# A change to a kernel

A Trainium2 kernel in Tile. Each change is traced through the code before it is run; then its result is given, and at the end why.

## The inputs

From the reference program:

~~~python
D_MODEL = 1024
BATCH = 1
SEQ = 256
DEPTH = 1
HEAD_DIM = 64
SWA_HEADS = 4
SWA_KV_HEADS = 2
SWA_WINDOW = 128
SWA_BLOCK = 128
MOBA_HEADS = 4
MOBA_BLOCK = 256
MOBA_TOPK = 3
MOBA_QCHUNK = 64
DN_HEADS = 4
DN_HEAD_DIM = 128
DN_CONV = 4
DN_CHUNK = 64
D_FF = 2816
FFN_CONV = 3
NORM_EPS = 1e-6
NEG_INF = -1e30
SWA_Q = SWA_HEADS * HEAD_DIM
SWA_KV = SWA_KV_HEADS * HEAD_DIM
MOBA_W = MOBA_HEADS * HEAD_DIM
DN_W = DN_HEADS * DN_HEAD_DIM
MIX_WIDTH = SWA_Q + MOBA_W + DN_W
IN_SPLIT_SIZES = (SWA_Q, SWA_KV, SWA_KV, MOBA_W, MOBA_W, MOBA_W, 3 * DN_W, DN_W, DN_HEADS, DN_HEADS)
IN_WIDTH = SWA_Q + 2 * SWA_KV + 3 * MOBA_W + 4 * DN_W + 2 * DN_HEADS
DEPTH_2 = 2
CHUNK = 64
N_A = DEPTH_2 // 2
N_B = DEPTH_2 - N_A
GMLP_BLOCK = 128
GATE_DIM = 2 * D_MODEL
A_GROUPS = 8
A_GROUP_DIM = GATE_DIM // A_GROUPS
B_HEADS = 8
QK_NOPE = 128
QK_ROPE = 64
V_HEAD = 128
Q_LORA = 384
KV_LORA = 256
ROPE_THETA = 10000.0
Q_BLOCK = 128
D_FF_2 = 4 * D_MODEL
EPS = 1e-6
def setup_inputs(seed=0):
    out = dict(first_inputs(seed))
    for name, value in second_inputs(seed + 1).items():
        if name != "x":
            out[name + "_2"] = value
    return out
def setup_inputs(seed=0):
    import zlib
    import numpy as np
    out = dict(_drawn_inputs(seed))
    spreads = {}
    factors = {'ffn_conv_b': 3.253,
     'a_ln_v_g_2': 7.473,
     'a_ln_v_b_2': 8.0,
     'b_q_norm_g_2': 8.0,
     'kv_src_norm_g_2': 7.498,
     'kv_a_norm_g_2': 6.149}
    for name, (base, spread) in spreads.items():
        noise = np.random.default_rng([zlib.crc32(name.encode()), seed]).standard_normal(out[name].shape)
        drawn = base * np.exp(spread * noise) if base else spread * noise
        out[name] = __import__('jax').numpy.asarray(drawn.astype(out[name].dtype))
    for name, factor in factors.items():
        out[name] = (out[name] * factor).astype(out[name].dtype)
    return out
~~~

## The kernel

This version passes the check below. Parts that the changes do not touch are left out, as marked.

~~~python
from collections import deque
from contextlib import ExitStack
import numpy as np
import concourse.bass as bass
import concourse.tile as tile
from concourse import mybir
F32 = mybir.dt.float32
F32R = mybir.dt.float32r
I32 = mybir.dt.int32
AF = mybir.ActivationFunctionType
ALU = mybir.AluOpType
AX = mybir.AxisListType
# ... lines 13 to 23 stand in the diff
def t3(a):
    return a.rearrange("p (h d) -> p h d", h=4)
def updown_plan(n, per=1):
    ev, nd = [], n // per
    for i in range(n):
        ev.append(("up", i))
        j = (i + 1) // per - 1 - LAG
        if (i + 1) % per == 0 and j >= 0:
            ev.append(("down", j))
    return ev + [("down", j) for j in range(nd - LAG, nd)]
# ... lines 34 to 42 stand in the diff
    seq += stage("a_u", "a_w_out", 8)
    seq += stage("w1_0", "w2_0", 16)
    seq += [("kv_a", 0), ("kv_a", 1), ("q_a", 0), ("q_a", 1)]
    seq += [("kv_b", 1), ("q_bp", 0), ("kv_b", 0), ("q_bn", 0), ("q_bn", 1)]
    seq += [("b_w_o", i) for i in range(4)]
    seq += stage("w1_1", "w2_1", 16)
    return seq
class Estimate:
    TABLES = {AF.Gelu: 1, AF.Gelu_apprx_tanh: 2, AF.Silu: 3, AF.Sin: 3, AF.Exp: 4, AF.Ln: 4}
    SEM = 0.1
    def __init__(self):
        self.free = dict.fromkeys(("PE", "ACT", "DVE", "POOL", "DMA"), 0.0)
        self.ready, self.last, self.rings, self.table, self.gone = {}, {}, {}, 0, set()
    def cost(self, eng, op, aps, args):
# ... lines 57 to 67 left out
        if eng == "DVE":
            if op == "reciprocal":
                return 0.07 + n / 120.0
            fast = not psum and len(aps) == 2 and op in ("tensor_scalar", "tensor_copy")
            return 0.07 + n / (1920.0 if fast else 960.0)
        return 0.15 + n / 400.0
    def op(self, eng, op, args, kw):
# ... lines 75 to 80 stand in the diff
        for o in outs:
            t = max(t, self.last.get(o, 0.0))
        t += self.cost(eng, op, aps, args)
        self.free[eng] = t
        for o in outs:
            self.ready[o] = (t, eng)
        for a in aps:
            self.last[a.name] = max(self.last.get(a.name, 0.0), t)
    def alloc(self, ring, bufs, name):
        q = self.rings.setdefault(ring, deque())
        q.append(name)
        if len(q) > bufs:
            gone = q.popleft()
            self.gone.add(gone)
            self.last[name] = self.last.get(gone, 0.0)
    def dma(self, out, nbytes):
        t = max(self.free["DMA"], self.last.get(out.name, 0.0) + 1.8) + nbytes / 360e3
        self.free["DMA"] = t
# ... lines 99 to 105 stand in the diff
    def __getattr__(self, op):
        f = getattr(self.eng, op)
        def call(*args, **kw):
            self.est.op(self.key, op, args, kw)
# ... lines 110 to 117 stand in the diff
    def __init__(self, tc, ap, out):
        self.tc, self.ap, self.out = tc, ap, out
        self.nc = nc = tc.nc
        self.est = Estimate()
        self.V, self.S = Engine(self.est, "DVE", nc.vector), Engine(self.est, "ACT", nc.scalar)
        self.G, self.T = Engine(self.est, "POOL", nc.gpsimd), Engine(self.est, "PE", nc.tensor)
        self.seq = weight_plan()
        self.loaded, self.chunks, self.used = 0, {}, 0
        self.split_at = 0
        self.slots = {"s": (SPLIT1, deque()), "s2": (SPLIT2, deque())}
        self.done = set()
        self.second = None
        self.threads, self.ev, self.born = [], {}, 0
        self.rings, self.released = {}, set()
    def spawn(self, prio, gen):
        self.born += 1
        th = [prio, self.born, gen, None]
        self.threads.append(th)
        self.threads.sort(key=lambda t: t[:2])
        return th
    def on(self, *names):
        return lambda: max(self.ev[n] for n in names) if all(n in self.ev for n in names) else None
    def set(self, name, *aps):
        self.ev[name] = self.est.at(aps) if aps else 0.0
    def join(self, ths):
        return lambda: None if any(t in self.threads for t in ths) else 0.0
# ... lines 144 to 150 stand in the diff
                if len(ring) == bufs:
                    if ring[0] not in self.released:
                        return None
                    t = max(t, self.est.last.get(ring[0], 0.0))
            return max([t, *(self.ev[e] for e in ev)])
# ... lines 156 to 181 left out
    def pool(self, ctx, name, **kw):
        return ctx.enter_context(self.tc.tile_pool(name=name, bufs=1, reuse_waits="tile", **kw))
    def tile(self, pool, shape, name, dtype=F32, tag=None, bufs=1):
        tag = tag or name
        t = pool.tile(list(shape), dtype, name=name, tag=tag, bufs=bufs)
        self.est.alloc((id(pool), tag), bufs, t.name)
        return t
    def rel(self, *banks):
        self.released.update(b.name for b in banks)
    def load(self, pool, name):
        a = self.ap[name]
        t = self.tile(pool, a.shape, "c_" + name, dtype=a.dtype)
        self.nc.sync.dma_start(t, a)
        self.est.dma(t, 4 * int(np.prod(a.shape)))
        return t
# ... lines 197 to 203 left out
    def sums(self):
        return self.tile(self.scr, [P, 8], "ss", bufs=8)
    def junk(self, n):
        return self.tile(self.scr, [P, 512], "junk")[:, :n]
    def split_pair(self, pool, shape, name, tag=None, bufs=1):
        return tuple(self.tile(pool, shape, name + s, dtype=F32R, tag=(tag or name) + s, bufs=bufs) for s in "hl")
# ... lines 210 to 232 stand in the diff
        return len(ring) < bufs or ring[0] in self.done
    def split_piece(self):
        c = self.chunks[self.split_at]
        if not c.pieces:
            tag = self.slot_of(c.index)
            bufs, ring = self.slots[tag]
            ring.append(c.index)
            if len(ring) > bufs:
                ring.popleft()
# ... lines 242 to 263 stand in the diff
    def free(self, *chunks):
        for c in chunks:
            self.done.add(c.index)
    def take(self, pool, shape, tag, *aps, bufs=2, ev=(), dtype=F32):
        key = (id(pool), tag)
        ring = self.rings.setdefault(key, (deque(), bufs))[0]
        yield self.need(*aps, slot=key, ev=ev)
        if len(ring) == bufs:
            assert ring.popleft() in self.released, tag
        t = self.tile(pool, shape, "r_" + tag, tag=tag, bufs=bufs, dtype=dtype)
        ring.append(t.name)
        return t
# ... lines 276 to 279 left out
    def bank(self, tag, *aps, ev=()):
        return (yield from self.take(self.psum, [P, 512], tag, *aps, ev=ev))
    def rstd(self, ss, k, n, parts=1):
        G, V = self.G, self.V
        r = self.tile(self.scr, [P, 8], "rstd", bufs=8)[:, :k]
        src = ss[:, :k]
        if parts == 2:
            V.tensor_tensor(r, ss[:, 0:k], ss[:, k:2 * k], op=ALU.add)
            src = r
# ... lines 289 to 291 left out
    def split(self, hi, lo, src):
        self.S.activation(hi, src, AF.Copy)
        self.V.tensor_tensor(lo, src, hi.bitcast(F32), op=ALU.subtract)
# ... lines 295 to 297 left out
    def mm3(self, o, lh, ll, rh, rl, first, last):
        T = self.T
        T.matmul(o, lh, rh, start=first, stop=False)
        T.matmul(o, lh, rl, start=False, stop=False)
        T.matmul(o, ll, rh, start=False, stop=last)
    def fm(self, o, w, c0, xT, nk):
# ... lines 304 to 307 left out
    def tm(self, o, w, xT, t, ks, k0=0, c0=0, n=None, first=True, last=True):
        n = n or w[0].shape[2]
        ts = slice(t * P, (t + 1) * P)
        for i, k in enumerate(ks):
            self.mm3(o, xT[0][:, k0 + k, ts], xT[1][:, k0 + k, ts], w[0][:, k, c0:c0 + n], w[1][:, k, c0:c0 + n],
                     first and i == 0, last and i == len(ks) - 1)
            yield None
    def new_acc(self, t):
        acc = []
# ... lines 317 to 319 left out
    def down(self, acc, w, aT, t, k0, first, last):
        for h in range(2):
            yield from self.tm(acc[h], w, aT, t, (0, 1), k0=k0, c0=h * 512, n=512, first=first, last=last)
    def up(self, w, xT):
        o = yield from self.bank("fm")
        for b in range(2):
            yield from self.fm(o[:, b * 256:(b + 1) * 256], w, b * P, xT, 8)
        return o
    def residual(self, t, acc, g_post=None):
        S, V, x = self.S, self.V, self.x[t]
# ... lines 330 to 335 left out
        ss, tmp = self.sums(), []
# ... lines 337 to 349 left out
    def rms(self, t):
        ss = self.sums()
# ... lines 352 to 358 left out
    def junction(self, t, dests, acc=None, post=None):
# ... lines 360 to 362 left out
        for g, xT, ev in dests:
            xg = []
# ... lines 365 to 369 left out
            for h in range(2):
# ... lines 371 to 374 left out
                sl = (slice(None), slice(4 * h, 4 * h + 4), slice(t * P, (t + 1) * P))
                self.split(xT[0][sl], xT[1][sl], tp.rearrange("p (k c) -> p k c", k=4))
                self.rel(tp)
            self.set((ev, t), xT[1])
# ... lines 379 to 384 stand in the diff
                yield self.on((names[0], t))
                for c in range(LAG):
                    if len(ws) <= c:
                        ws.append((yield from self.chunk(names[0], c)))
                    o = (yield from self.bank("fm"))[:, :256]
                    yield from self.tm(o, ws[c].view(8), xT, t, range(8))
                    st[t, c] = self.tile(pool, [P, 256], "tmst", bufs=2 * LAG)
# ... lines 392 to 406 stand in the diff
                    continue
                c = yield from self.chunk(names[0], i)
# ... lines 409 to 416 stand in the diff
            if acc is None:
                acc = [[], []]
                for t in range(2):
                    acc[t] = yield from self.new_acc(t)
            c = yield from self.chunk(names[1], i)
# ... lines 422 to 435 left out
    def copy_out(self, dst, src):
        yield src
        self.S.activation(dst, src, AF.Copy)
        self.rel(src)
    def next_norm(self, t, acc, dests, post=None):
# ... lines 441 to 446 left out
    def run(self):
        with ExitStack() as ctx:
# ... lines 449 to 451 left out
            self.scr = self.pool(ctx, "scr")
            self.psum = self.pool(ctx, "psum", space=bass.MemoryType.PSUM)
            ctx.enter_context(self.tc.manual_schedule())
            self.spawn(9, self.main(ctx))
            self.run_threads()
# ... lines 457 to 476 stand in the diff
        with ExitStack() as s:
            yield from self.mixer(self.pool(s, "mix"))
# ... lines 479 to 495 left out
    def ffn(self, pool):
        S, V = self.S, self.V
        taps = self.load(pool, "ffn_taps")
        aT, seen = {}, {}
        def block(i, o):
# ... lines 501 to 534 left out
    def gmlp(self, pool):
        S, V, T, G = self.S, self.V, self.T, self.G
# ... lines 537 to 546 left out
        hT = self.hT
        st = [self.tile(self.scr, [P, 4, 6], "bst", bufs=2) for t in range(2)]
# ... lines 549 to 553 left out
        def v_out(o, c, t):
            yield o
            S.activation(v[t][:, c * 256:(c + 1) * 256], o, AF.Gelu)
            self.rel(o)
            if c % 2:
                yield v[t]
                V.bn_stats(st[t][:, c // 2, :], v[t][:, (c - 1) * 256:(c + 1) * 256])
# ... lines 561 to 573 left out
        ws = []
# ... lines 575 to 592 left out
        def block(i, o):
# ... lines 594 to 616 left out
    def mlp(self, l, pool, tail, gains):
        S, V = self.S, self.V
        aT = {}
        def block(i, o):
            r = yield from self.take(pool, [P, 512], "r", o)
            q = yield from self.take(pool, [P, 512], "q")
            S.activation(r, o, AF.Relu)
            self.rel(o)
            yield r
            V.tensor_tensor(q, r, r, op=ALU.mult)
            self.rel(r)
            yield q
            aT[i] = yield from self.take_aT(pool, i, LAG + 1)
            self.split(aT[i][0].rearrange("p a b -> p (a b)"), aT[i][1].rearrange("p a b -> p (a b)"), q)
            self.rel(q)
            self.set((f"w1_{l}", "block", i), aT[i][1])
# ... lines 633 to 638 left out
        V, x = self.V, self.x[t]
# ... lines 640 to 645 left out
    def attend(self, pool, lane, scores, nk, scale, sinks, vs, dv, dst):
        S, V, T = self.S, self.V, self.T
        s, bank = yield from scores()
        sm = self.tile(pool, [P, 16], f"sm{lane}", bufs=2)
        mx, nmx, den, es, rd = (sm[:, 2 * i:2 * i + 2] for i in range(5))
        yield s
        V.tensor_reduce(mx, s, axis=AX.X, op=ALU.max)
        if sinks is not None:
# ... lines 654 to 660 stand in the diff
                         accum_out=den[:, j:j + 1])
        if bank is not None:
            self.rel(bank)
        if sinks is not None:
# ... lines 665 to 672 left out
        tp = yield from self.bank("tp", p)
# ... lines 674 to 688 left out
    def mixer(self, pool):
        S, V, T = self.S, self.V, self.T
        hT = self.hT
# ... lines 692 to 695 left out
        taps = self.load(pool, "dn_taps")
        small = self.tile(pool, [P, 16], "small")
        self.bcast(small[:, 0:4], "dn_a_log")
        self.bcast(small[:, 4:8], "dn_dt_bias")
# ... lines 700 to 713 stand in the diff
                o = (yield from self.bank("fm"))[:, :n]
                for i in range(2):
# ... lines 716 to 733 stand in the diff
                a = yield from self.take(pool, [P, 256], "cva", o)
                S.activation(a, u, AF.Copy, scale=taps[:, blk, 3:4])
                yield a
                for d in (1, 2, 3):
# ... lines 738 to 753 stand in the diff
            n = 2 if c < 3 else 1
            S.activation(self.qk[:, 2 * c:2 * c + n, :].rearrange("p a b -> p (a b)"), o[:, :256 * n], AF.Copy,
# ... lines 756 to 769 stand in the diff
            if t:
                yield self.join(dn + lanes)
            acc = None
            for i in range(4):
                yield self.on(*[("o", t, 2 * i + b) for b in range(2)])
# ... lines 775 to 808 stand in the diff
                                               op0=ALU.mult, op1=ALU.add)
# ... lines 810 to 823 stand in the diff
        def col(a):
            return a[:, :, None].to_broadcast([P, 4, P])
        def tile4(n):
            return self.tile(pool, [P, 512], f"{n}{t}")
        def mask(m):
            return m[:, None, :].to_broadcast([P, 4, P])
        g_ = self.tile(pool, [P, 48], f"gate{t}")
# ... lines 831 to 836 stand in the diff
        V.tensor_scalar(c["beta"], c["beta"], 1.0, None, op0=ALU.add)
        V.reciprocal(c["beta"], c["beta"])
        V.tensor_scalar(c["nbeta"], c["beta"], -1.0, None, op0=ALU.mult)
        V.tensor_tensor(c["x"], vt[:, 388:392], self.dtb, op=ALU.add)
        V.tensor_scalar(c["sp"], c["x"], -1.0, None, op0=ALU.mult)
# ... lines 842 to 861 left out
        for h in range(4):
            V.scalar_tensor_tensor(N[:, HS[h]], gb[:, HS[h]], c["G"][:, h:h + 1], K["ms"], op0=ALU.subtract,
                                   op1=ALU.max)
            V.scalar_tensor_tensor(aT[:, HS[h]], gb[:, HS[h]], c["G"][:, h:h + 1], K["nmt"], op0=ALU.subtract,
                                   op1=ALU.min)
        self.rel(gb)
# ... lines 868 to 880 stand in the diff
                S.activation(self.junk(P), o[:, HS[h]], AF.Square, accum_out=ss[:, h:h + 1])
            yield ss
            r = self.rstd(ss, 4, 1.0)
            yield r
            if scale is not None:
                V.tensor_scalar(c["qs"], r, scale, None, op0=ALU.mult)
                r = c["qs"]
            V.tensor_tensor(t3(dst), t3(o), col(r), op=ALU.mult)
            self.rel(o)
        def flipped(dst, src):
            o = yield from self.bank("tp", src)
            self.transposes(o, src, 4)
            yield o
            S.activation(dst, o, AF.Copy)
# ... lines 895 to 901 stand in the diff
        for h in range(4):
            T.matmul(gram[:, HS[h]], knT[:, HS[h]], knT[:, HS[h]], start=True, stop=True)
        yield gram
        for h in range(4):
# ... lines 906 to 920 stand in the diff
            o = yield from self.bank("acc%d" % t, qnT, aT)
            for h in range(4):
                T.matmul(o[:, HS[h]], knT[:, HS[h]], qnT[:, HS[h]], start=True, stop=True)
            yield o
            V.tensor_tensor(aT, o, aT, op=ALU.mult)
            self.rel(o)
# ... lines 927 to 938 stand in the diff
                T.matmul(o[:, HS[h]], N[:, HS[h]], Vi[:, HS[h]], start=True, stop=True)
            yield o
            V.tensor_tensor(t3(Z), t3(o), mask(K[f"lv{lv}"]), op=ALU.mult)
            self.rel(o)
            o = yield from self.bank("acc%d" % t, Z, Ti)
            for h in range(4):
                T.matmul(o[:, HS[h]], Ti[:, HS[h]], Z[:, HS[h]], start=True, stop=True)
            yield o
            V.tensor_tensor(Vi, o, Vi, op=ALU.add)
# ... lines 948 to 953 stand in the diff
                T.matmul(o[:, HS[h]], kn[:, HS[h]], Vi[:, HS[h]], start=True, stop=True)
            yield o
            S.activation(Z, o, AF.Copy, scale=-1.0)
            self.rel(o)
            yield self.on("S1")
# ... lines 959 to 968 left out
        if not t:
            self.S1 = qn
            o = yield from self.bank("tp", vn)
            for h in range(4):
                T.matmul(o[:, HS[h]], kn[:, HS[h]], vn[:, HS[h]], start=True, stop=True)
            yield o
            V.tensor_copy(self.S1, o)
# ... lines 976 to 1005 stand in the diff
        fr = self.bcast(self.tile(pool, [P, 32], "freq"), "inv_freq")
        pf = self.tile(pool, [P, 2], "pos_f")
        V.tensor_copy(pf, pi)
        cs = self.tile(pool, [P, 2, 2, 32], "cs")
# ... lines 1010 to 1022 left out
        V.scalar_tensor_tensor(n, n, -2 * np.pi, a, op0=ALU.mult, op1=ALU.add)
        V.tensor_scalar(n, n, np.pi / 2, pi_lo, op0=ALU.add, op1=ALU.min)
        V.tensor_scalar(n, n, -pi_lo, None, op0=ALU.max)
        V.tensor_scalar(a, a, pi_lo, -pi_lo, op0=ALU.min, op1=ALU.max)
# ... lines 1027 to 1037 stand in the diff
        V.tensor_tensor(dst[:, :, :32], a, b, op=ALU.subtract)
# ... lines 1039 to 1044 stand in the diff
        self.gl = self.tile(pool, [P, 640], "gl")
        self.bcast(self.gl[:, 0:256], "kv_a_g")
        self.bcast(self.gl[:, 256:640], "q_g")
        self.ckT = self.split_pair(pool, [P, 2, 2 * P], "ckT")
        self.cqT = self.split_pair(pool, [P, 3, 2 * P], "cqT")
        self.kpT = self.tile(pool, [P, 2 * P], "kpT")
    def latents(self, pool):
        S, V, T = self.S, self.V, self.T
        flags, gl = self.flags, self.gl
        def latent(t, o, n, g0, dst, ev):
            ts = slice(t * P, (t + 1) * P)
            ss = self.sums()
# ... lines 1057 to 1063 left out
            if ev == "ck":
                kr = self.tile(pool, [P, 1, 64], "kr", bufs=2)
                S.activation(kr[:, 0, :], o[:, 256:320], AF.Copy)
            self.rel(o)
            tp = yield from self.bank("tp", cn)
            self.transposes(tp, cn, n // P)
            yield tp
            self.split(dst[0][:, :, ts], dst[1][:, :, ts], tp[:, :n].rearrange("p (k c) -> p k c", c=P))
            self.rel(tp)
# ... lines 1073 to 1079 stand in the diff
                yield tp
                S.activation(self.kpT[:66, ts], tp[:66, :P], AF.Copy)
                self.rel(tp)
        lat = []
        ws = {}
# ... lines 1085 to 1098 left out
    def mla(self, pool):
        S, V, T = self.S, self.V, self.T
        flags, ckT, cqT, kpT = self.flags, self.ckT, self.cqT, self.kpT
        wv = yield from self.chunk("kv_b", 1)
        wp = yield from self.chunk("q_bp", 0)
        vt, qpT = [], self.tile(pool, [P, 8, 2 * P], "qpT")
        def rotary(t, o):
            yield o
# ... lines 1107 to 1113 stand in the diff
                    T.transpose(tp[:66, h * P:(h + 1) * P], qp[:, h, :], self.ident)
                self.rel(qp)
                yield tp
                S.activation(qpT[:66, 4 * h4:4 * h4 + 4, t * P:(t + 1) * P],
                             tp[:66].rearrange("p (h c) -> p h c", h=4), AF.Copy)
# ... lines 1119 to 1130 stand in the diff
                o = yield from self.bank("fm")
# ... lines 1132 to 1138 stand in the diff
        def lane(l):
            for t in range(2):
                nk = (t + 1) * P
                ts = slice(t * P, (t + 1) * P)
                for m in (l, l + 2):
                    yield self.on(("qp", t), ("kq", m))
                    def scores():
                        bank = yield from self.bank("acc1")
# ... lines 1147 to 1152 left out
                    def dst(o):
                        sl = (slice(None), slice(2 * m, 2 * m + 2), ts)
                        self.split(oT[0][sl], oT[1][sl], o[:, :256].rearrange("p (h c) -> p h c", h=2))
                        self.set(("m", t, m), oT[1])
                    vs = [[vt[b][:, (2 * m + j) * P:(2 * m + j + 1) * P] for b in range(t + 1)] for j in range(2)]
                    yield from self.attend(pool, l, scores, nk, SCALE_MLA, None, vs, P, dst)
# ... lines 1159 to 1165 stand in the diff
        for m in range(4):
            o = yield from self.bank("fm")
            for b in range(2):
                yield from self.fm(o[:, b * 256:(b + 1) * 256], wk.view(2), (2 * m + b) * P, ckT, 2)
            ko = self.spawn(1, self.copy_out(kT[:, 2 * m:2 * m + 2, :].rearrange("p a b -> p (a b)"), o))
# ... lines 1171 to 1180 left out
        ws = []
# ... lines 1182 to 1207 left out
    rel = (P + i)[:, None] - np.arange(2 * P)[None, :]
# ... lines 1209 to 1216 left out
def layouts(inp):
# ... lines 1218 to 1255 left out
    qn = [192 * h + c for h in range(8) for c in range(128)]
# ... lines 1257 to 1288 left out
~~~

## The check

Each version is built for the chip and then run in the instruction-level simulator with its race detector on. The run must end, and the outputs must be finite and agree with the reference within bounds. A version can fail by a data race, a semaphore race, a deadlock, NaN or inf, wrong values, a read of memory that it has not written, or a refusal by the build. The simulator fills memory that was never written with NaN and refuses most reads of bytes that still belong to an earlier tile. Tile gives a tile its slot at its first write; tiles of one tag take their slots in the order in which the code first writes them, while other ready work may be reordered; a deadlock over slots is found when the kernel is built. The race detector takes semaphore waits and drains, with what follows from them, as order. Queue order serves between TensorE's matmuls and transposes, except in the row-tile case below; on another engine it does not order a compute instruction's write after an earlier compute instruction's read, whatever the distance. It also counts as data races, when nothing orders them, two engines on one PSUM bank and 32-partition quadrant, reads included; two matmuls from different row tiles of one tiling mode into one bank and quadrant; and two Pool instructions in which different Q7 cores both read or both write the same 16 partitions, the cores being counted from each operand's start partition. A wait on an engine's compute instruction covers its earlier compute instructions. Most reads of SBUF or PSUM bytes last written under another tensor's name are refused, padding included.

## Change 1, to the kernel above

~~~diff
--- before.py
+++ after.py
@@ -13,11 +13,12 @@
 P = 128
 D = 1024
 EPS = 1e-6
-LAG = 3
+LAG = 4
 SPLIT1, SPLIT2 = 4, 1
-AHEAD = 2
+RAW = 4
+AHEAD = 5
 PUMP = 0.3
-SLACK = 0.1
+SLACK = 0.05
 BIG = 1e30
 SCALE_MLA = 192.0 ** -0.5
 HALVES = (slice(0, 512), slice(512, 1024))
@@ -34,9 +35,10 @@
 def weight_plan():
     def stage(up, down, n, per=1):
         return [(up if k == "up" else down, i) for k, i in updown_plan(n, per)]
-    seq = [("w_z", 0), ("w_z", 1), ("w_v", 0), ("w_v", 1)]
-    seq += [("w_c", i) for i in (2, 3, 0, 1, 4, 5)]
-    seq += [("w_qk", i) for i in range(4)]
+    seq = [("w_v", 0), ("w_v", 1), ("w_c", 2), ("w_c", 3)]
+    seq += [("w_c", i) for i in (0, 1, 4, 5)]
+    seq += [("w_qk", i) for i in (0, 2, 1, 3)]
+    seq += [("w_z", 0), ("w_z", 1)]
     seq += [("w_out", i) for i in range(4)]
     seq += stage("w_up", "w_down", 22, 2)
     seq += [("a_v", i) for i in range(8)]
@@ -75,6 +77,7 @@
         aps = [v for v in (*args, *kw.values()) if isinstance(v, bass.AP)]
         assert not any(a.name in self.gone for a in aps), [a.name for a in aps]
         outs = [aps[0].name] + ([kw["accum_out"].name] if "accum_out" in kw else [])
+        assert all(a.name in self.ready for a in aps if a.name not in outs), [a.name for a in aps]
         t = self.free[eng]
         for a in aps:
             t = max(t, self.ready.get(a.name, (0.0, eng))[0] + (self.SEM if self.ready.get(a.name, (0, eng))[1] != eng else 0))
@@ -99,7 +102,9 @@
         self.ready[out.name] = (t + 0.9, "DMA")
         self.last[out.name] = t + 0.9
     def at(self, aps):
-        return max(self.ready.get(a.name, (0.0, ""))[0] for a in aps) + self.SEM
+        if any(a.name not in self.ready for a in aps):
+            return None
+        return max(self.ready[a.name][0] for a in aps) + self.SEM
 class Engine:
     def __init__(self, est, key, eng):
         self.est, self.key, self.eng = est, key, eng
@@ -110,8 +115,8 @@
             return f(*args, **kw)
         return call
 class Chunk:
-    def __init__(self, index, raw, hi, lo, n):
-        self.index, self.raw, self.hi, self.lo, self.n, self.pieces = index, raw, hi, lo, n, 0
+    def __init__(self, index, n):
+        self.index, self.n, self.raw, self.hi, self.lo, self.pieces = index, n, [], None, None, 0
     def view(self, kc):
         return tuple(w[:, :self.n].rearrange("p (k f) -> p k f", k=kc) for w in (self.hi, self.lo))
 class Kernel:
@@ -144,7 +149,7 @@
     def need(self, *aps, slot=None, ev=()):
         def f():
             t = self.est.at(aps) if aps else 0.0
-            if not all(e in self.ev for e in ev):
+            if t is None or not all(e in self.ev for e in ev):
                 return None
             if slot is not None:
                 ring, bufs = self.rings.setdefault(slot, (deque(), 2))
@@ -210,23 +215,25 @@
     def new_xT(self):
         return self.split_pair(self.pers, [P, 8, 2 * P], "xT")
     def dma_next(self):
-        i = self.loaded
+        i, half = divmod(self.loaded, 2)
         if i >= len(self.seq):
             return
         self.loaded += 1
         name, j = self.seq[i]
         src = self.ap[name]
-        n = src.shape[2]
-        raw = self.tile(self.stream, [P, 2048], "raw", bufs=2)
-        self.nc.sync.dma_start(raw[:, :n], src[j])
-        self.est.dma(raw, 4 * P * n)
-        self.chunks[i] = Chunk(i, raw, None, None, n)
+        n, h = src.shape[2], src.shape[2] // 2
+        raw = self.tile(self.stream, [P, 1024], "raw", bufs=RAW)
+        self.nc.sync.dma_start(raw[:, :h], src[j][:, half * h:(half + 1) * h])
+        self.est.dma(raw, 4 * P * h)
+        if not half:
+            self.chunks[i] = Chunk(i, n)
+        self.chunks[i].raw.append(raw[:, :h])
     def slot_of(self, i):
         return "s2" if self.second is not None and i % (SPLIT1 + SPLIT2) >= SPLIT1 else "s"
     def can_split(self):
-        if self.split_at >= self.loaded:
+        c = self.chunks.get(self.split_at)
+        if c is None or c.pieces == len(c.raw):
             return False
-        c = self.chunks[self.split_at]
         if c.pieces:
             return True
         bufs, ring = self.slots[self.slot_of(self.split_at)]
@@ -242,22 +249,25 @@
             c.hi, c.lo = self.split_pair(self.second if tag == "s2" else self.stream, [P, 2048], tag, bufs=bufs)
         h = c.n // 2
         a = slice(c.pieces * h, (c.pieces + 1) * h)
-        self.split(c.hi[:, a], c.lo[:, a], c.raw[:, a])
+        self.split(c.hi[:, a], c.lo[:, a], c.raw[c.pieces])
         c.pieces += 1
         if c.pieces == 2:
             self.split_at += 1
-            self.dma_next()
+        self.dma_next()
+    def raw_at(self):
+        c = self.chunks[self.split_at]
+        return self.est.at([c.raw[c.pieces]])
     def pump(self):
         e = self.est
         while (self.split_at < min(self.used + AHEAD, len(self.seq)) and self.can_split()
-               and max(e.free["ACT"], e.free["DVE"], e.at([self.chunks[self.split_at].raw])) < e.free["PE"] + PUMP):
+               and max(e.free["ACT"], e.free["DVE"], self.raw_at()) < e.free["PE"] + PUMP):
             self.split_piece()
     def chunk(self, name, j):
         i = self.used
         assert self.seq[i] == (name, j), (self.seq[i], name, j)
         self.used += 1
         while self.split_at <= i:
-            yield lambda: self.est.at([self.chunks[self.split_at].raw]) if self.can_split() else None
+            yield lambda: self.raw_at() if self.can_split() else None
             if self.split_at <= i:
                 self.split_piece()
         return self.chunks[i]
@@ -379,6 +389,13 @@
     def updown(self, names, n, per, pool, block, aT, tail, stagger, gains=()):
         S, xT, nd = self.S, self.hT, n // per
         acc, st, last = None, {}, []
+        def first(c):
+            o = yield from self.bank("tp", st[0, c], st[1, c])
+            for b in range(2):
+                for t in range(2):
+                    self.T.transpose(o[:, b * 256 + t * P:b * 256 + (t + 1) * P], st[t, c][:, b * P:(b + 1) * P],
+                                     self.ident)
+            yield from block(c, o)
         if stagger:
             ws = []
             for t in range(2):
@@ -392,15 +409,9 @@
                     self.spawn(1, self.copy_out(st[t, c], o))
                     if t:
                         self.free(ws[c])
+                        self.spawn(1, first(c))
         else:
             yield self.on((names[0], 0), (names[0], 1))
-        def first(c):
-            o = yield from self.bank("tp", st[0, c], st[1, c])
-            for b in range(2):
-                for t in range(2):
-                    self.T.transpose(o[:, b * 256 + t * P:b * 256 + (t + 1) * P], st[t, c][:, b * P:(b + 1) * P],
-                                     self.ident)
-            yield from block(c, o)
         for kind, i in updown_plan(n, per):
             if kind == "up":
                 if stagger and i < LAG:
@@ -409,8 +420,6 @@
                 o = yield from self.up(c.view(8), xT)
                 self.free(c)
                 self.spawn(1, block(i, o))
-                if stagger and i < 2 * LAG:
-                    self.spawn(1, first(i - LAG))
                 if i == n // 2:
                     self.g = [self.gain(g) for g in gains]
                 continue
@@ -457,20 +466,22 @@
             assert self.used == len(self.seq)
     def main(self, ctx):
         ap = self.ap
-        self.x = []
-        for t in range(2):
-            xt = self.tile(self.pers, [P, D], f"x{t}")
-            self.nc.sync.dma_start(xt, ap["x"][t * P:(t + 1) * P])
-            self.est.dma(xt, 4 * P * D)
-            self.x.append(xt)
+        self.x = [self.tile(self.pers, [P, D], f"x{t}") for t in range(2)]
+        def load_x(t):
+            for h in HALVES:
+                self.nc.sync.dma_start(self.x[t][:, h], ap["x"][t * P:(t + 1) * P, h])
+                self.est.dma(self.x[t], 2 * P * D)
+        load_x(0)
+        self.ident = self.load(self.consts, "ident")
         g = self.gain("mix_pre_norm")
-        self.ident = self.load(self.consts, "ident")
+        self.dma_next()
+        load_x(1)
+        for _ in range(RAW - 1):
+            self.dma_next()
         self.mhalf = self.tile(self.consts, [P, 8], "mhalf")
         self.G.memset(self.mhalf, -0.5)
         self.one = self.tile(self.consts, [P, 1], "one")
         self.G.memset(self.one, 1.0)
-        self.dma_next()
-        self.dma_next()
         self.hT = self.new_xT()
         for t in range(2):
             self.spawn(0, self.junction(t, [(g, self.hT, "w_in")]))
@@ -654,7 +665,7 @@
             V.tensor_tensor(mx, mx, sinks, op=ALU.max)
             V.tensor_tensor(es, sinks, mx, op=ALU.subtract)
         V.tensor_scalar(nmx, mx, -scale, None, op0=ALU.mult)
-        p = self.tile(pool, [P, 2, 2 * P], f"p{lane}")
+        p = s if bank is None else self.tile(pool, [P, 2, 2 * P], f"p{lane}")
         yield nmx
         for j in range(2):
             S.activation(p[:, j, :nk], s[:, j, :], AF.Exp, bias=nmx[:, j:j + 1], scale=scale,
@@ -700,14 +711,14 @@
         self.bcast(small[:, 8:12], "swa_sinks")
         self.nea, self.dtb, self.sinks = small[:, 0:4], small[:, 4:8], small[:, 8:12]
         dnn = self.bcast(self.tile(pool, [P, P], "dnn"), "dn_norm")
-        def gate_out(o, z):
+        def gate_out(o, z, t):
             yield o
             S.activation(z, o, AF.Silu)
             self.rel(o)
             yield z
             V.tensor_tensor(t3(z), t3(z), dnn[:, None, :].to_broadcast([P, 4, P]), op=ALU.mult)
-        self.sz, self.vt = [], []
-        for name, n in (("w_z", 512), ("w_v", 392)):
+            self.set(("z", t), z)
+        def token_products(name, n, out):
             w = []
             for t in range(2):
                 yield self.on(("w_in", t))
@@ -716,18 +727,19 @@
                     if t == 0:
                         w.append((yield from self.chunk(name, i)))
                     yield from self.tm(o, w[i].view(4), hT, t, range(4), k0=4 * i, first=i == 0, last=i == 1)
-                if name == "w_z":
-                    self.sz.append(self.tile(pool, [P, 512], f"sz{t}"))
-                    self.spawn(1, gate_out(o, self.sz[t]))
-                else:
-                    self.vt.append(self.tile(pool, [P, 392], f"vt{t}"))
-                    self.spawn(1, self.copy_out(self.vt[t], o))
-            self.free(*w)
-        self.mixT = None
-        self.qkT = self.tile(pool, [P, 8, 2 * P], "qkT", tag="big0")
-        self.vT = self.tile(pool, [P, 8, 2 * P], "vT", tag="big1")[:, 0:4, :]
-        dn = [self.spawn(2 + t, self.delta(pool, t)) for t in range(2)]
-        def conv(i, c, o):
+                    if t:
+                        self.free(w[i])
+                out(t, o)
+        self.vt = [self.tile(pool, [P, 392], f"vt{t}") for t in range(2)]
+        dn = []
+        def v_out(t, o):
+            dn.append(self.spawn(2 + t, self.delta(pool, t, self.spawn(1, self.copy_out(self.vt[t], o)))))
+        yield from token_products("w_v", 392, v_out)
+        self.mixA = self.split_pair(pool, [P, 4, 2 * P], "mixA")
+        self.mixB = None
+        self.cT = [self.tile(pool, [P, 4, 2 * P], "cT%d" % i) for i in range(3)]
+        def conv(c, o):
+            dst = self.cT[c // 2]
             for b in range(2):
                 blk = 2 * c + b
                 u = o[:, b * 256:(b + 1) * 256]
@@ -738,16 +750,18 @@
                     V.scalar_tensor_tensor(a[:, d:], u[:, :256 - d], taps[:, blk, 3 - d:4 - d], a[:, d:],
                                            op0=ALU.mult, op1=ALU.add)
                 yield a
-                S.activation(self.qkT[:, blk, :] if blk < 8 else self.vT[:, blk - 8, :], a, AF.Silu)
+                S.activation(dst[:, blk % 4, :], a, AF.Silu)
                 self.rel(a)
             self.rel(o)
-            if i % 2:
-                self.set("kqv"[i // 2], self.qkT if i < 4 else self.vT)
-        for i, c in enumerate((2, 3, 0, 1, 4, 5)):
-            w = yield from self.chunk("w_c", c)
-            o = yield from self.up(w.view(8), hT)
-            self.free(w)
-            self.spawn(1, conv(i, c, o))
+            if c % 2:
+                self.set("qkv"[c // 2], dst)
+        def conv_products(cs):
+            for c in cs:
+                w = yield from self.chunk("w_c", c)
+                o = yield from self.up(w.view(8), hT)
+                self.free(w)
+                self.spawn(1, conv(c, o))
+        yield from conv_products((2, 3, 0, 1, 4, 5))
         self.qk = self.tile(pool, [P, 7, 2 * P], "qk")
         def qk_out(c, o):
             yield o
@@ -756,14 +770,22 @@
                          scale=0.125 if c < 2 else 1.0)
             self.rel(o)
             self.set(("qk", c), self.qk)
-        for c in range(4):
+        lanes = [self.spawn(4 + l, self.mix_lane(pool, l)) for l in range(2)]
+        for c in (0, 2, 1, 3):
             w = yield from self.chunk("w_qk", c)
             o = yield from self.bank("fm")
             for b in range(2 if c < 3 else 1):
                 yield from self.fm(o[:, b * 256:(b + 1) * 256], w.view(8), b * P, hT, 8)
             self.free(w)
             self.spawn(1, qk_out(c, o))
-        lanes = [self.spawn(4 + l, self.mix_lane(pool, l)) for l in range(2)]
+        sz = []
+        def z_out(t, o):
+            if not sz:
+                sz.append(self.tile(pool, [P, 2, 512], "sz", tag="cT1"))
+                self.sz = [sz[0][:, t, :] for t in range(2)]
+            self.spawn(1, gate_out(o, self.sz[t], t))
+        yield self.on(("k", 0), ("k", 1))
+        yield from token_products("w_z", 512, z_out)
         g = self.g = [self.gain("mix_post_norm"), self.gain("ffn_pre_norm")]
         ws = []
         for t in range(2):
@@ -775,34 +797,28 @@
                 acc = acc or (yield from self.new_acc(t))
                 if t == 0:
                     ws.append((yield from self.chunk("w_out", i)))
-                yield from self.down(acc, ws[i].view(2), self.mixT, t, 2 * i, i == 0, i == 3)
+                yield from self.down(acc, ws[i].view(2), self.mixA if i < 2 else self.mixB, t, 2 * (i % 2), i == 0, i == 3)
                 if t:
                     self.free(ws[i])
             self.next_norm(t, acc, [(g[1], "w_up")], g[0])
-    def get_mixT(self, pool):
-        if self.mixT is None:
-            self.mixT = (self.tile(pool, [P, 8, 2 * P], "mixTh", dtype=F32R, tag="big0"),
-                         self.tile(pool, [P, 8, 2 * P], "mixTl", dtype=F32R, tag="big1"))
-        return self.mixT
     def mix_lane(self, pool, lane):
         V, T, qk = self.V, self.T, self.qk
         slopes = ((2.0 ** -1, 2.0 ** -5), (2.0 ** -3, 2.0 ** -7), (2.0 ** -2, 2.0 ** -4), (2.0 ** -6, 2.0 ** -8))
         kblk = (4, 4, 5, 6)
         vcol = ((0, 64), (0, 64), (128, 192), (256, 320))
-        yield self.on(("qkv", 0), ("qkv", 1))
         for t in range(2):
             nk = (t + 1) * P
             for m in (lane, lane + 2):
-                yield self.on(*[("qk", c) for c in (0, 1, 2, 3)])
+                yield self.on(*[("qk", c) for c in ((0, 2), (0, 2), (1, 2), (1, 3))[m]])
                 rel = self.alibi["swa" if m < 2 else "moba"][:, 2 * P - nk:]
                 def scores():
                     sc = []
                     for j in range(2):
                         pr = slice(64 * j, 64 * j + 64)
-                        o = yield from self.bank("fm")
+                        o = yield from self.bank(("fm", "acc1")[j])
                         T.matmul(o[:, :nk], qk[pr, m, t * P:(t + 1) * P], qk[pr, kblk[m], :nk], start=True, stop=True)
                         sc.append(o)
-                    s = self.tile(pool, [P, 2, 2 * P], f"s{lane}")[:, :, :nk]
+                    s = self.tile(pool, [P, 2, 2 * P], f"p{lane}")[:, :, :nk]
                     yield sc
                     for j in range(2):
                         V.scalar_tensor_tensor(s[:, j, :], rel, -slopes[m][j], sc[j][:, :nk],
@@ -810,14 +826,13 @@
                     self.rel(*sc)
                     return s, None
                 def dst(o):
-                    mixT = self.get_mixT(pool)
-                    ts = slice(t * P, (t + 1) * P)
-                    self.split(mixT[0][:, m, ts], mixT[1][:, m, ts], o[:, :P])
-                    self.set(("o", t, m), mixT[1])
+                    h, l = (a[:, m, t * P:(t + 1) * P] for a in self.mixA)
+                    self.split(h, l, o[:, :P])
+                    self.set(("o", t, m), l)
                 vs = [[self.vt[b][:, vcol[m][j]:vcol[m][j] + 64] for b in range(t + 1)] for j in range(2)]
                 yield from self.attend(pool, lane, scores, nk, 1.0, self.sinks[:, 2 * m:2 * m + 2] if m < 2 else None,
                                        vs, 64, dst)
-    def delta(self, pool, t):
+    def delta(self, pool, t, copied):
         S, V, T, K = self.S, self.V, self.T, self.K
         ident, one = self.ident, self.one
         HS = [slice(h * P, (h + 1) * P) for h in range(4)]
@@ -831,6 +846,8 @@
         c = {n: g_[:, 4 * i:4 * i + 4] for i, n in enumerate(
             ("beta", "nbeta", "g", "G", "eG", "x", "sp", "kd", "beG", "rq", "qs"))}
         vt = self.vt[t]
+        yield self.join([copied])
+        yield vt
         if t == 0:
             S.activation(self.nea, self.nea, AF.Exp)
         S.activation(c["beta"], vt[:, 384:388], AF.Exp, scale=-1.0)
@@ -868,13 +885,13 @@
         yield aT
         S.activation(N, N, AF.Exp, scale=-1.0)
         S.activation(aT, aT, AF.Exp)
-        def token_major(src, h0):
+        def token_major(src):
             o = yield from self.bank("tp", src)
             for h in range(4):
-                T.transpose(o[:, HS[h]], src[:, h0 + h, t * P:(t + 1) * P], ident)
+                T.transpose(o[:, HS[h]], src[:, h, t * P:(t + 1) * P], ident)
             return o
-        def normed(src, h0, dst, scale):
-            o = yield from token_major(src, h0)
+        def normed(src, dst, scale):
+            o = yield from token_major(src)
             ss = self.sums()
             yield o
             for h in range(4):
@@ -895,7 +912,8 @@
             self.rel(o)
         yield self.on("k")
         kn, knT = tile4("kn"), tile4("knT")
-        yield from normed(self.qkT, 4, kn, None)
+        yield from normed(self.cT[1], kn, None)
+        self.set(("k", t), kn)
         yield from flipped(knT, kn)
         V.tensor_tensor(t3(kn), t3(kn), col(c["beG"] if t else c["kd"]), op=ALU.mult)
         gram = yield from self.bank("acc%d" % t, knT, N)
@@ -906,15 +924,14 @@
             V.scalar_tensor_tensor(N[:, HS[h]], gram[:, HS[h]], c["nbeta"][:, h:h + 1], N[:, HS[h]],
                                    op0=ALU.mult, op1=ALU.mult)
         self.rel(gram)
-        Ti, Vi, Z = tile4("Ti"), tile4("Vi"), tile4("qnT")
+        Ti, Vi, Z = tile4("Ti"), tile4("Vi"), tile4("Z")
         V.tensor_tensor(t3(Ti), t3(N), mask(K["m1"]), op=ALU.mult)
         V.tensor_tensor(t3(Ti), t3(Ti), mask(ident), op=ALU.add)
         yield from flipped(Vi, Ti)
-        qn, ru = tile4("qn"), tile4("ru")
-        qnT = Z
+        qn, ru, qnT = tile4("qn"), tile4("ru"), tile4("qnT")
         def queries():
             yield self.on("q")
-            yield from normed(self.qkT, 0, qn, 128.0 ** -0.5)
+            yield from normed(self.cT[0], qn, 128.0 ** -0.5)
             yield from flipped(qnT, qn)
             if t:
                 V.tensor_tensor(t3(qn), t3(qn), col(c["eG"]), op=ALU.mult)
@@ -927,12 +944,12 @@
             if t:
                 yield from flipped(knT, qn)
             yield self.on("v")
-            o = yield from token_major(self.vT, 0)
+            o = yield from token_major(self.cT[2])
             yield o
             V.tensor_tensor(t3(ru), t3(o), col(c["beta"]), op=ALU.mult)
             self.rel(o)
             self.set(("qkv", t))
-        yield from queries()
+        qs = self.spawn(8, queries())
         for lv in range(6):
             o = yield from self.bank("acc%d" % t, Vi, N)
             for h in range(4):
@@ -948,6 +965,7 @@
             self.rel(o)
             if lv < 5:
                 yield from flipped(Ti, Vi)
+        yield self.join([qs])
         if t:
             o = yield from self.bank("tp", Vi)
             for h in range(4):
@@ -976,30 +994,32 @@
             self.rel(o)
             self.set("S1", self.S1)
         o = yield from self.bank("tp", vn)
-        ss = self.sums()
         for h in range(4):
             if t:
                 T.matmul(o[:, HS[h]], knT[:, HS[h]], self.S1[:, HS[h]], start=True, stop=False)
             T.matmul(o[:, HS[h]], aT[:, HS[h]], vn[:, HS[h]], start=not t, stop=True)
         yield o
+        ss = self.sums()
         for h in range(4):
             S.activation(self.junk(P), o[:, HS[h]], AF.Square, accum_out=ss[:, h:h + 1])
         og = ru
-        V.tensor_tensor(og, o, self.sz[t], op=ALU.mult)
-        self.rel(o)
         yield ss
         r = self.rstd(ss, 4, 128.0)
         yield r
-        V.tensor_tensor(t3(og), t3(og), col(r), op=ALU.mult)
+        V.tensor_tensor(t3(og), t3(o), col(r), op=ALU.mult)
+        self.rel(o)
+        yield self.on(("z", t))
+        V.tensor_tensor(og, og, self.sz[t], op=ALU.mult)
         tp = yield from self.bank("tp", og)
         self.transposes(tp, og, 4)
         yield tp
-        mixT = self.get_mixT(pool)
-        sl = (slice(None), slice(4, 8), slice(t * P, (t + 1) * P))
-        self.split(mixT[0][sl], mixT[1][sl], t3(tp))
+        if self.mixB is None:
+            self.mixB = tuple(self.tile(pool, [P, 4, 2 * P], "mixB%d" % i, dtype=F32R, tag="cT%d" % i) for i in (0, 2))
+        h, l = (a[:, :, t * P:(t + 1) * P] for a in self.mixB)
+        self.split(h, l, t3(tp))
         self.rel(tp)
         for b in range(4, 8):
-            self.set(("o", t, b), mixT[1])
+            self.set(("o", t, b), l)
     def angles(self, pool):
         S, V = self.S, self.V
         pi = self.load(pool, "pos")
@@ -1027,11 +1047,11 @@
         S.activation(cs[:, :, 0, :], n.rearrange("p (t f) -> p t f", t=2), AF.Sin)
         S.activation(cs[:, :, 1, :], a.rearrange("p (t f) -> p t f", t=2), AF.Sin)
         return cs
-    def rope(self, pool, dst, src, t, nh):
+    def rope(self, dst, src, t, nh):
         V = self.V
         c, s = (self.cs[:, t, i:i + 1, :].to_broadcast([P, nh, 32]) for i in range(2))
         x1, x2 = src[:, :, :32], src[:, :, 32:]
-        m = self.tile(pool, [P, 512], "ropet", tag="pt0").rearrange("p (a h d) -> p a h d", a=2, h=8)
+        m = (yield from self.take(self.scr, [P, 512], "xg")).rearrange("p (a h d) -> p a h d", a=2, h=8)
         a, b = m[:, 0, :nh], m[:, 1, :nh]
         V.tensor_tensor(a, x1, c, op=ALU.mult)
         V.tensor_tensor(b, x2, s, op=ALU.mult)
@@ -1039,6 +1059,7 @@
         V.tensor_tensor(a, x2, c, op=ALU.mult)
         V.tensor_tensor(b, x1, s, op=ALU.mult)
         V.tensor_tensor(dst[:, :, 32:64], a, b, op=ALU.add)
+        self.rel(m)
     def latent_setup(self, pool):
         self.flags = self.load(pool, "mla_flags")
         self.cs = self.angles(pool)
@@ -1073,7 +1094,7 @@
             self.set((ev, t), dst[1])
             if ev == "ck":
                 kp = self.tile(pool, [P, 1, 66], "kp", bufs=2)
-                self.rope(pool, kp, kr, t, 1)
+                yield from self.rope(kp, kr, t, 1)
                 V.tensor_copy(kp[:, 0, 64:66], flags[:, 4 + 2 * t:6 + 2 * t])
                 tp = yield from self.bank("tp", kp)
                 T.transpose(tp[:66, :P], kp[:, 0, :], self.ident)
@@ -1107,7 +1128,7 @@
             for h4 in range(2):
                 qp = yield from self.take(pool, [P, 4, 66], "qp", bufs=1)
                 src = o[:, h4 * 256:(h4 + 1) * 256].rearrange("p (h d) -> p h d", h=4)
-                self.rope(pool, qp, src, t, 4)
+                yield from self.rope(qp, src, t, 4)
                 V.tensor_copy(qp[:, :, 64:66], flags[:, None, 2 * t:2 * t + 2].to_broadcast([P, 4, 2]))
                 tp = yield from self.bank("tp", qp)
                 for h in range(4):
@@ -1119,12 +1140,7 @@
                 self.rel(tp)
             self.rel(o)
             self.set(("qp", t), qpT)
-        rot = []
         for t in range(2):
-            yield self.on(("cq", t))
-            o = yield from self.bank("acc0")
-            yield from self.tm(o, wp.view(3), cqT, t, range(3))
-            rot.append(self.spawn(1, rotary(t, o)))
             yield self.on(("ck", t))
             v = self.tile(pool, [P, 1024], f"vm{t}")
             for h in range(2):
@@ -1132,7 +1148,13 @@
                 yield from self.tm(o, wv.view(2), ckT, t, range(2), c0=512 * h, n=512)
                 self.spawn(1, self.copy_out(v[:, HALVES[h]], o))
             vt.append(v)
-        self.free(wv, wp)
+            if t:
+                self.free(wv)
+            yield self.on(("cq", t))
+            o = yield from self.bank("acc0")
+            yield from self.tm(o, wp.view(3), cqT, t, range(3))
+            self.spawn(1, rotary(t, o))
+        self.free(wp)
         kT = self.tile(pool, [P, 8, 2 * P], "kT")
         qT = self.tile(pool, [P, 8, 2 * P], "qT")
         oT = self.split_pair(pool, [P, 8, 2 * P], "oT")
@@ -1159,7 +1181,6 @@
         def pair_ready(m, outs):
             yield self.join(outs)
             self.set(("kq", m), kT, qT)
-        yield self.join(rot)
         lanes = [self.spawn(2 + l, lane(l)) for l in range(2)]
         wk = yield from self.chunk("kv_b", 0)
         wq = None
~~~

### Trace

1. The diff, hunk by hunk.
- Constants: `LAG` 3 to 4, `RAW` 4, `AHEAD` 5, `SLACK` 0.05.
- `weight_plan`: `w_z` moves behind `w_qk`, and `w_qk` runs 0, 2, 1, 3.
- `Estimate.op` and `at`: an assert that inputs are known, and None for unknown ones.
- `Chunk`, `dma_next`, `can_split`, `split_piece`, `raw_at`: half-chunk raw tiles `[P, 1024]`, four slots.
- `updown`: `first(c)` is spawned at t = 1.
- `main`: x is loaded in halves, and four half loads are primed.
- `attend`: exp in place when `bank is None`.
- `mixer`: `token_products`, tiles `cT0..2`, `mixA`, late z. `sz` takes tag `cT1`; `mixB` takes tags `cT0` and `cT2`.
- `mix_lane`: banks `fm` and `acc1`, tag `p{lane}`, finer `qk` events.
- `delta`: waits for the copy of `vt`, runs `queries` as a thread, has its own `Z`, and gates last.
- `rope`: scratch from the `xg` ring. `mla`: loop order changes and `join(rot)` goes.

2. Weight order against use. `token_products("w_v")` takes v 0, 1. `conv_products((2, 3, 0, 1, 4, 5))` follows, then `for c in (0, 2, 1, 3)`, then z 0, 1, then `w_out`. The plan lists exactly this, so the assert in `chunk` holds.

3. Raw halves. The primed calls have `loaded` 0 to 3: chunk 0 halves 0 and 1, chunk 1 halves 0 and 1. The split of piece 0 reads `c.raw[0]`, then `self.dma_next()` issues the fifth half, which takes the slot just read.
Each later piece frees one slot and requests one. At the end `dma_next` returns early and the remaining four halves drain. `can_split` is false when `c.pieces == len(c.raw)`, so no absent half is indexed. For `w_v`, with eight k blocks over two chunks, n = 4·392 = 1568 and h = 784. Columns 0–783 and 784–1567 land in the matching slices, and each raw tile is read only over its h written columns.

4. Does `LAG = 4` run out of split slots? The staggered part holds `ws[0..3]`; ring `s` has `SPLIT1` = 4. No fifth chunk is requested before t = 1, where `self.free(ws[c])` releases them in order. `tmst` has 2·4 = 8 slots for 2·4 tiles. In the `mlp` block `take_aT(pool, i, LAG + 1)` gives five: blocks 0 to 3 from `first`, block 4 from the main loop, then down 0.
For the plan with per = 2, down 0 appears at i = 9 (5 − 1 − 4 = 0). The weight plan and the loop share `updown_plan`. No slot cycle shows.

5. `first` spawned early: `bank("tp", st[0, c], st[1, c])` now gives None until both copies are issued, since `at` returns None for unknown names. Transposes therefore cannot be emitted before `copy_out` writes `st`. The definition now precedes the spawn. Closed.

6. The new assert needs every input whose tile is not also an output known to `Estimate`. Printed producers go through `Engine` or `est.dma`; `bcast` stands in lines left out and is not judged. x halves are both issued in `load_x` before the junction threads start.

7. `sz` over `cT1`. Both are 4·256·4 = 2·512·4 = 4096 bytes. Could z write before delta 1 reads K? Main runs `yield self.on(("k", 0), ("k", 1))`, and each event is set after `normed(self.cT[1], kn, None)`, whose transposes are the only printed reads of `cT1`. Every read is emitted before `sz`'s first write, and Tile adds the wait. `mul` by `sz` follows `self.on(("z", t))`, set after the gate multiply.

8. `mixB` over `cT0` and `cT2`. Delta 0 can create it when its own work ends; do delta 1's queries necessarily precede that? No event printed says so: `self.on(("z", t))` depends only on the two k events. If delta 1's `token_major(self.cT[2])` came later, `self.gone` would trip the assert in `Estimate.op`.
The timing: delta 0 must first pass six levels of three dependent bank trips each, join its own queries, form S1 and await z. z comes from main at priority 9 and behind four `w_qk` chunks and two `w_z` chunks. Delta 1's queries have priority 8 and need q and v, which are ready before `w_qk` finishes. They contain only a few bank trips. The order is likely but rests on the scheduler.

9. Queries beside the levels. Levels write `Z`, `Vi`, `Ti` and read `N`; queries write `qn`, `qnT`, `aT`, `ru`, and for t = 1 `knT`. `Z` formerly aliased `qnT`; now `tile4("Z")` is separate. The gram read of `knT` is emitted before the spawn, and the product of `knT` with `qnT` precedes `flipped(knT, qn)` inside one thread. `yield self.join([qs])` precedes later use of these tiles. Each thread holds one PSUM bank at a time and frees it without needing another.

10. Lane banks. A lane holds `fm` while it waits for `acc1`. Printed holders of `acc1` then are delta 1, its queries and the other lane, which release without needing another `fm`; main takes `acc1` accumulators, if at all, after `join(dn + lanes)`. The PSUM page of the Trainium skill counts writes from different row tiles of one tiling mode into one bank and quadrant at the same time as a collision. The two matmuls start at partitions 0 and 64 but go to different banks, so none arises.

11. `new_acc(0)` could take `acc0` while delta 0 still needs it. Its lines are left out. Compared with the former flow, the levels start earlier (no wait for q and v) and `w_out` starts behind two more chunks, so this margin grows.

12. `qk` events: heads 0 and 1 read blocks 0, 1 (c = 0) and block 4 (c = 2). Head 2 reads blocks 2 and 5 (c = 1, 2), head 3 blocks 3 and 6 (c = 1, 3). The tuple says `(0, 2), (0, 2), (1, 2), (1, 3)`. Correct. `vt` copies were spawned long before at priority 1.

13. In-place exp: `p = s`, width nk, both operands the same elements of SBUF on ScalarE; the maximum was read before. One `p{lane}` slot per lane is reused only by the next head of the same sequential thread.

14. Output indexing: `2 * (i % 2)` with `mixA` for i < 2 and `mixB` after maps blocks 0–3 and 4–7. Gating after the norm gives o·r·sz, the same product as before, since the sum of squares was always over `o`.

15. Delta start: only t = 0 exponentiates `nea`. Delta 1 waits for the copy of `vt[1]`, made after `vt[0]`'s, so delta 0 emits its exp first under the printed priorities.

16. `rope`: `take(self.scr, [P, 512], "xg")` then `self.rel(m)`. No further resource is awaited while `m` is held. The ring's other users are in lines left out. Removing `join(rot)` is covered by `self.on(("qp", t), ("kq", m))` in the lane. `wv` and `wp` are freed after their last matmul is emitted.

17. Space in the mixer: removed 16 KiB (`big0`, `big1`), 4 KiB (`s0`, `s1`), 4 KiB (`sz0`, `sz1`); added 8 (`mixA`), 12 (`cT`), 4 (`Z0`, `Z1`). The net is zero. `raw` stays at 16 KiB. `tmst` and `aT` grow by a few KiB; the total cannot be formed.

18. Weighing. No certain fault was found. The riskiest access is `mixB`'s first write over `cT0` and `cT2`; it is covered only by the length of delta 0's chain and the late z, ending in `yield self.on(("z", t))`. Failing that, a builder assert would be met first. The forecast is a pass.

Verdict before the run: it passes the check (chance of passing: 69 in 100).

### Result

The version passed the check.

## Why change 1 passed

A near version read memory that it had not written, or went out of bounds:

~~~text
RuntimeError: Attempt to read data for sbuf tensor vt0_109 (id: 22) accessed memory that's uninitialized
~~~

From that version to this one:

~~~diff
--- before.py
+++ after.py
@@ -78,4 +78,5 @@
         assert not any(a.name in self.gone for a in aps), [a.name for a in aps]
         outs = [aps[0].name] + ([kw["accum_out"].name] if "accum_out" in kw else [])
+        assert all(a.name in self.ready for a in aps if a.name not in outs), [a.name for a in aps]
         t = self.free[eng]
         for a in aps:
@@ -102,5 +103,7 @@
         self.last[out.name] = t + 0.9
     def at(self, aps):
-        return max(self.ready.get(a.name, (0.0, ""))[0] for a in aps) + self.SEM
+        if any(a.name not in self.ready for a in aps):
+            return None
+        return max(self.ready[a.name][0] for a in aps) + self.SEM
 class Engine:
     def __init__(self, est, key, eng):
@@ -147,5 +150,5 @@
         def f():
             t = self.est.at(aps) if aps else 0.0
-            if not all(e in self.ev for e in ev):
+            if t is None or not all(e in self.ev for e in ev):
                 return None
             if slot is not None:
@@ -731,6 +734,5 @@
         dn = []
         def v_out(t, o):
-            self.spawn(1, self.copy_out(self.vt[t], o))
-            dn.append(self.spawn(2 + t, self.delta(pool, t)))
+            dn.append(self.spawn(2 + t, self.delta(pool, t, self.spawn(1, self.copy_out(self.vt[t], o)))))
         yield from token_products("w_v", 392, v_out)
         self.mixA = self.split_pair(pool, [P, 4, 2 * P], "mixA")
@@ -831,5 +833,5 @@
                 yield from self.attend(pool, lane, scores, nk, 1.0, self.sinks[:, 2 * m:2 * m + 2] if m < 2 else None,
                                        vs, 64, dst)
-    def delta(self, pool, t):
+    def delta(self, pool, t, copied):
         S, V, T, K = self.S, self.V, self.T, self.K
         ident, one = self.ident, self.one
@@ -845,4 +847,6 @@
             ("beta", "nbeta", "g", "G", "eG", "x", "sp", "kd", "beG", "rq", "qs"))}
         vt = self.vt[t]
+        yield self.join([copied])
+        yield vt
         if t == 0:
             S.activation(self.nea, self.nea, AF.Exp)
~~~

The easiest place to break was the start of `delta`, which this change spawns inside `v_out`, next to the copy that fills `vt[t]`.

In the near version `v_out` ran `self.spawn(1, self.copy_out(self.vt[t], o))` and then spawned `delta(pool, t)`. `copy_out` first does `yield src`, so its `S.activation` can be emitted later. That `delta` had no yield before its first use of `vt`, the activation on `vt[:, 384:388]`. Tile derives dependencies from the order in which the code emits accesses, so a read emitted before its writer has nothing to wait for. The message names `vt0_109` as uninitialized, which fits; the instruction is not named, so that read is the likely one.

`yield self.join([copied])` holds `delta` until the copy thread has ended. `yield vt` then waits for its estimated time. `at` now answers None for a tile with no known writer, where it counted such a tile as ready at 0.0 and added `SEM`.

The rule comes from the code and the message: the write must be emitted before the read. In the kernel before the change, `delta` was spawned only after both token products, so the copy of `vt[0]` had likely been emitted; the scheduler's lines are left out.

On a chip. No chip run of this version is shown, and a pass in the simulator leaves that open.

The trace in hindsight. The forecast was right. Step 15 touches the deciding line ("Delta 1 waits for the copy of `vt[1]`") but uses it only to order the `nea` exponential; it never asks whether `vt[0]` could be read unwritten. Step 5 explains the None from `at`, for `st` only.

Step 8 is false in "six levels of three dependent bank trips each": `flipped` runs only `if lv < 5`, so there are 5·3 + 2 = 17 trips, not 18. Its doubt, `mixB` over `cT0` and `cT2`, is settled for this schedule by the pass.

Steps 6, 11 and 16 rest partly on left-out lines (`bcast`, `new_acc`, other `xg` users). The pass settles those for the simulator.

To carry over. When a change spawns a consumer thread beside the thread that fills its input, check that the consumer waits for that copy to have been emitted before its first read, not merely for an estimated time.
